# A change to a kernel

A Trainium2 kernel in raw Bass. Each change is traced through the code before it is run; then its result is given, and at the end why.

## The inputs

From the reference program:

~~~python
D_MODEL = 1024
BATCH = 1
SEQ = 512
DEPTH = 1
DEC_BATCH = 8
DEC_SEQ = 1
PAST_LEN = 1024
PAGE_SIZE = 128
POOL_WIDTH = 256
POOL_WINDOWS = (2, 4, 8, 16)
POOL_GROUPS = len(POOL_WINDOWS)
POOL_GROUP_DIM = POOL_WIDTH // POOL_GROUPS
POOL_BUF = max(POOL_WINDOWS) - 1
ATTN_HEADS = 6
HEAD_DIM = 64
ATTN_WIDTH = ATTN_HEADS * HEAD_DIM
DILATED = ((128, 1), (512, 4), (2048, 16))
ATTN_REACH = max(w for w, _ in DILATED)
ATTN_BLOCK = 128
CONV_WIDTH = D_MODEL - POOL_WIDTH - ATTN_WIDTH
CONV_KERNEL = 31
CONV_BUF = CONV_KERNEL - 1
MIX_WIDTH = POOL_WIDTH + ATTN_WIDTH + CONV_WIDTH
IN_PROJ_WIDTH = POOL_WIDTH + 3 * ATTN_WIDTH + 2 * CONV_WIDTH
N_EXPERTS = 32
TOP_K = 4
D_EXPERT = D_MODEL
SWIGLU_ALPHA = 1.702
SWIGLU_LIMIT = 7.0
MOE_BLOCK = 128
DEEPNORM_ALPHA = (2 * DEPTH) ** 0.25
DEEPNORM_BETA = (8 * DEPTH) ** -0.25
LN_EPS = 1e-5
kernel_name = "hymba_pool_dilated_conformer_moe_step"
~~~

The reference program's inputs, by name, type and shape:

~~~text
x_prompt: float32 [1, 512, 1024]
x_sample: float32 [8, 1, 1024]
state_pool: float32 [1, 8, 15, 256]
state_conv: float32 [1, 8, 30, 384]
cache_attn_k: float32 [1, 8, 1024, 6, 64]
cache_attn_v: float32 [1, 8, 1024, 6, 64]
w_in: float32 [1, 1024, 2176]
pool_w: float32 [1, 4, 64, 64]
pool_scale: float32 [1, 256]
conv_w: float32 [1, 31, 384]
conv_b: float32 [1, 384]
conv_ln_g: float32 [1, 384]
conv_ln_b: float32 [1, 384]
w_o: float32 [1, 1024, 1024]
ln1_g: float32 [1, 1024]
ln1_b: float32 [1, 1024]
router_w: float32 [1, 1024, 32]
router_b: float32 [1, 32]
expert_w_in: float32 [1, 32, 1024, 2048]
expert_b_in: float32 [1, 32, 2048]
expert_w_out: float32 [1, 32, 1024, 1024]
expert_b_out: float32 [1, 32, 1024]
ln2_g: float32 [1, 1024]
ln2_b: float32 [1, 1024]
~~~

## The kernel

This version passes the check below. Parts that the changes do not touch are left out, as marked.

~~~python
import math
from contextlib import ExitStack
import numpy as np
import concourse.bass as bass
from concourse import mybir
F32 = mybir.dt.float32
BF16 = mybir.dt.bfloat16
F16 = mybir.dt.float16
I32 = mybir.dt.int32
U32 = mybir.dt.uint32
ALU = mybir.AluOpType
ACT = mybir.ActivationFunctionType
AX = mybir.AxisListType
P = 128
D = 1024
KT = D // P
SEQ = 512
NS = 8
R = SEQ + NS
HALF = R // 2
NT = SEQ // P
POOLW, ATTW, CONVW = 256, 384, 384
NH, HD = 6, 64
# ... lines 24 to 30 left out
NE, TOPK = 32, 4
FF = 1024
# ... lines 33 to 38 left out
GS = 32
NQ = 4
QC = D // NQ
JG = 5
JR = JG * GS
MAXR = -(-R // GS)
MAXN = -(-R // JR)
MAXQ = JG * MAXN
MAXJ = NE + (TOPK * R - NE) // JR
# ... lines 48 to 52 left out
PAD0 = R + 4
ORDER = (0, 30, 10, 9, 15, 11, 22, 1, 25, 21, 24, 7, 18, 5, 17, 14, 23, 2, 28, 19, 4, 16, 12, 26, 8, 20, 3, 27, 6, 29, 13, 31)
def _columns(widths):
    at, out = 0, {}
# ... lines 57 to 60 left out
CONST, NCONST = _columns([
    ("ident", P), ("tri", P), ("ones", P), ("mean", P), ("invw", 2), ("cnt", 2 * PBUF), ("wmask", 2 * PBUF),
    ("spread", NH * NS), ("headof", NH), ("sbias", 2 * P + 1), ("gather", NS),
    ("diag", NH * NS), ("quarter", 1), ("part", NT + 1), ("tile0", NT + 1), ("exp", NE),
    ("over", MAXN), ("job", 1), ("step", MAXR - 1), ("stride", MAXR - 1), ("id32", GS), ("tie", NE), ("tie1", 1), ("place", NE), ("rowhead", NH), ("rowof", 2 * NS)])
CHAN, NCHAN = _columns([("taps", 3 * TAPS), ("cb", 3), ("cg", 3), ("cbeta", 3), ("ps", 2)])
# ... lines 67 to 77 left out
def constants():
    c = np.zeros((P, NCONST), np.float32)
    def put(name, a):
        lo, hi = CONST[name]
        a = np.asarray(a, np.float32)
        c[:a.shape[0], lo:hi] = a.reshape(a.shape[0], hi - lo)
# ... lines 84 to 102 left out
    put("part", np.tile(NQ * p[:, None], (1, NT + 1)))
    put("tile0", np.tile(NQ * P * np.arange(NT + 1), (P, 1)))
# ... lines 105 to 115 left out
    put("rowof", np.arange(NS)[None, None, :] == (np.arange(2)[:, None] * NQ + (p // GS)[:, None, None]))
    put("id32", (p[:, None] % GS == np.arange(GS)) & (p[:, None] < 3 * NE))
    return c
def empty_lists():
    return np.tile(np.array([NQ * PAD0, 0.0], np.float32), (GS, NE * MAXQ, 1))
# ... lines 121 to 141 left out
def attention_steps():
    steps, turns = [], []
    for n in range(NSTEPS + 2):
        steps += [name for name, at in SAMPLE_AT if at == n]
        steps += [f"rest{2 * i + h}" for i in REST_AT if REST_AT[i] == n for h in range(2)]
        steps += [f"part{c}" for c in PART_AT if PART_AT[c] == n]
# ... lines 148 to 155 left out
    at = {name: [("pair", i % 2)] for i, name in enumerate(FIRST_STEPS)}
# ... lines 157 to 170 left out
class Chain:
    def __init__(self, eng, sem, base=0):
        self.eng, self.sem, self.base, self.n = eng, sem, base, 0
    def mark(self, ins):
        self.n += 1
        ins.then_inc(self.sem, 1)
        return self.n
    def wait(self, n=None):
        self.eng.wait_ge(self.sem, self.base + (self.n if n is None else n))
    def do(self, ins):
        self.mark(ins)
        self.wait()
def layer(nc, xT, x_prompt, x_sample, pool_prefix, conv_prefix, state_pool, state_conv, cache_k, cache_v,
          w_in, pool_w, chan, w_o, ln1_g, ln1_b, router_w, router_b, e_in, e_brow, e_out, e_bout,
          ln2_g, ln2_b, consts, lists0, pbias,
          y_prompt, y_sample, p_pool, p_conv, p_k, p_v, s_pool, s_conv, s_k, s_v):
    x1_dram = nc.dram_tensor("x1_rows", [R, D], F32).ap()
    acc_dram = nc.dram_tensor("acc_rows", [R, D], F32).ap()
    q_dram = nc.dram_tensor("sample_queries", [NS, ATTW], F32).ap()
    lists_dram = nc.dram_tensor("list_rows", [GS, NE * MAXQ, 2], F32).ap()
    with ExitStack() as outer:
# ... lines 192 to 198 left out
        brow = keep("brow", [P, NQ, 2, QC], BF16)
        drow = keep("drow", [P, D], BF16)
        jobs = keep("jobs", [1, 6, NJT], I32)
        count = keep("job_count", [1, 1], I32)
        def C(name, rows=P):
            lo, hi = CONST[name]
            return cst[0:rows, lo:hi]
# ... lines 206 to 213 left out
def first_block(nc, o):
    xT, x_prompt, x_sample, w_in, w_o, cache_k, cache_v, state_pool, state_conv = (
        o[k] for k in "xT x_prompt x_sample w_in w_o cache_k cache_v state_pool state_conv".split())
    ring, lists, lists_in, more_lists_in, jobs, count, brow, drow, C, load_unit = (
        o[k] for k in "ring lists lists_in more_lists_in jobs count brow drow C load_unit".split())
# ... lines 219 to 223 left out
    def tiles_of(lo, hi):
        first = (lo - ATTN_IN) // P if lo >= ATTN_IN else (2 * CONVW + lo) // P
        return slice(first, first + (hi - lo) // P)
    pb = flat[:, 0:NH * SEQ].rearrange("p (h q) -> p h q", h=NH)
    sc0 = NH * SEQ
    sc = flat[:, sc0:sc0 + 4 * SEQ].rearrange("p (u h q) -> p u h q", u=2, h=2)
    pt0 = sc0 + 4 * SEQ
    assert pt0 <= KT * 2 * CONVW
    pt = flat[:, pt0:pt0 + 4 * SEQ].rearrange("p (u h q) -> p u h q", u=2, h=2)
    qb0 = pt0 + 4 * SEQ
    wo0 = qb0 + NS * ATTW
    hole = KT * PROJ
    def wo(k):
        at = hole if k == NPART - 1 else wo0 + (k if k < NPART - 1 else k - 1) * D
        return flat[:, at:at + D]
    kc0 = 6 * 4096 - NS * 2 * ATTW
    assert wo0 + (KT - 1) * D <= hole and hole + D <= kc0
    kc = flat[:, kc0:].rearrange("p (b t f) -> p b t f", b=NS, t=2)
    vc = kc
    with ExitStack() as ctx:
        def sb(name, shape, dt=F32):
            return ctx.enter_context(nc.sbuf_tensor(name, shape, dt))
        def bsem(name):
            return ctx.enter_context(nc.semaphore(name))
        xt = sb("xt", [P, KT, R])
        late = xt[:, :, :].rearrange("p k r -> p (k r)")
        l1g, l1b = late[:, 0:D], late[:, D:2 * D]
        x1t = late[:, 2 * D:4 * D].rearrange("p (u k r) -> p u k r", u=2, k=KT)
        mix = sb("mix", [P, KT, R])
        scr = mix[:, 2:4, :]
        scr2 = mix[:, 4:6, :]
        prod = mix[:, 2:4, :].rearrange("p a r -> p (a r)")[:, 0:2 * ATTW].rearrange("p (t f) -> p t f", t=2)
        up = sb("up", [P, 2, PBUF + R])
        qkv = sb("qkv", [P, 6 * R + 2 * FF])
# ... lines 258 to 265 stand in the diff
        cy = conv[:, 6 * R + 3 * CBUF:9 * R + 3 * CBUF].rearrange("p (i r) -> p i r", i=3)
        rst = u[:, 0, 0:R]
        x1 = conv[:, 0:NT * D].rearrange("p (u n) -> p u n", u=NT)
        qb = flat[:, qb0:qb0 + NS * ATTW].rearrange("p (s f) -> p s f", s=NS)
        ktok = sb("ktok", [P, 2, ATTW])
        row8 = sb("row8", [NS, D])
        ksam, qsam = row8[:, 0:ATTW], row8[:, ATTW:2 * ATTW]
        x1t4 = late[:, 3 * D:3 * D + KT * NS].rearrange("p (k r) -> p k r", k=KT)
        chan = sb("chan_sb", [P, NCHAN])
        pw = sb("pw", [P, 2, P])
        ppre = sb("ppre", [P, 2, NS, PBUF])
        cpre = sb("cpre", [P, 3, NS, CBUF])
        rw = sb("rw", [P, KT, NE])
        rb = sb("rb", [1, NE])
        st = sb("st", [NS + CBUF, POOLW + CONVW])
        ssc = up[:, 1, 2 * P:2 * P + 2 * NH * NS].rearrange("p (t c) -> p t c", t=2)
        s48 = sb("s48", [NH * NS, 2 * P + 1])
        tab = late[:, 2 * D:2 * D + 12 * NE].rearrange("p (k e) -> p k e", e=NE)
        above = late[:, 3 * D:3 * D + NE * MAXN].rearrange("p (e t) -> p e t", t=MAXN)
        fields = late[:, 2 * D + 12 * NE:2 * D + 12 * NE + 9]
        more = late[:, 2 * D + 13 * NE:2 * D + 13 * NE + JG - 1]
        jf = late[0:1, 2 * D + 14 * NE:2 * D + 14 * NE + 3 * P].rearrange("p (k b) -> p k b", k=3)
        placed = late[0:NE, 2 * D + 26 * NE:2 * D + 28 * NE].rearrange("p (k e) -> p k e", e=NE)
        beats = late[0:NE, 2 * D + 28 * NE:2 * D + 29 * NE]
        own = late[0:NE, 2 * D + 29 * NE:2 * D + 29 * NE + 4]
        jw = late[0:1, 2 * D + 30 * NE:2 * D + 30 * NE + NWORD]
        col48 = sb("col48", [NH * NS, 8])
        ps48 = conv[:, NT * D:NT * D + 2 * NS * GS].rearrange("p (t s c) -> p t s c", t=2, s=NS)
        weighed = late[:, 3 * D + P:3 * D + P + 2 * ATTW].rearrange("p (g f) -> p g f", g=2)
        dg48 = sb("dg48", [NH * NS, NH * NS])
        dnew = sb("dnew", [NS, NH, NS])
        sn = sb("sn", [NS, NH])
        negm = sb("negm", [P, 4, 2 * NSTEPS])
# ... lines 299 to 317 left out
        def chn(name):
            lo, hi = CHAN[name]
            return chan[:, lo:hi]
# ... lines 321 to 334 left out
        totals, total_column = bS[0][0:NE, 0:NE], bS[0][0:NE, NE:NE + 1]
        in_order = bS[1][:, 0:2 * NE]
        ld = {k: bsem(f"ld_{k}") for k in
              "xt_first xt_second xt2 gate0_first gate0_second a0 gate1 a1 gate2 a2 k q v pool cst chan pw ppre cpre rw rb kc vc pb wo wo2 l1 xr xr4 brow bout qb"
              .split()}
        pe_step = bsem("pe_step")
        pair_free = [bsem(f"pair_free{i}") for i in range(2)]
        half_free = [bsem(f"half_free{i}") for i in range(2)]
        zeroed = bsem("zeroed")
        copied = bsem("state_copied")
        stored = bsem("stored")
        k_stored = [bsem(f"k_stored{i}") for i in range(2)]
        conv_done = bsem("conv_done")
        centered = bsem("centered")
        squared = bsem("squared")
        z_done = bsem("z_done")
        rst_done = bsem("rst_done")
        var_ready = bsem("ln1_var_ready")
        rstd_ready = bsem("ln1_rstd_ready")
        swish = bsem("swish")
        conv_out = bsem("conv_out")
        pool_d = bsem("pool_d")
        scored = bsem("sample_scored")
        sn_done = bsem("new_scored")
        s_exp = bsem("sample_exp")
        s_neg = bsem("sample_negmax")
        s_prob = bsem("sample_prob")
        qk_done = bsem("qk_done")
        s_max = bsem("row_max")
        exp_done = bsem("exp_done")
        normed = bsem("normed")
        tr_done = [bsem(f"turned_in_psum{q}") for q in range(2)]
# ... lines 367 to 373 stand in the diff
        heads_kept = bsem("sample_heads_kept")
        probs_zero = bsem("sample_probs_zero")
        bf_ready = bsem("bf16_constants_ready")
        lg_done = bsem("lg_done")
        top_neg = bsem("top_neg")
        top_exp = bsem("top_exp")
        m_ready = bsem("members_ready")
        rank_done = bsem("rank_done")
# ... lines 382 to 388 stand in the diff
        ordered = bsem("counts_in_order")
        fields_ready = bsem("fields_ready")
        fields_turned = bsem("fields_turned")
        dve = bsem("dve_chain")
        act = bsem("act_chain")
        pool = bsem("pool_chain")
        def stepped(eng, name):
            eng.wait_ge(pe_step, STEP[name] + 1)
        def freed(name, n=0):
            kind, i = SLOTS[name][n][0]
            return pair_free[i] if kind == "pair" else half_free[i]
        def emptied(eng, name):
            for n, (_, nth) in enumerate(SLOTS[name]):
                eng.wait_ge(freed(name, n), nth + 1)
        def rows(i):
            return P if i < NT else NS
        def halves(ap):
            return ap.rearrange("p (h r) -> p h r", h=2)
        block = ctx.enter_context(nc.Block())
        @block.sync
        def _(sp):
            def proj_cols(name, lo, hi):
                sp.dma_start(wtile[:, tiles_of(lo, hi)], w_in[:, lo // P:hi // P]).then_inc(ld[name], 16)
            c0 = POOLW + 3 * ATTW
            gate0 = tiles_of(c0 + CONVW, c0 + CONVW + P)
            for name, ks in (("first", slice(0, KT // 2)), ("second", slice(KT // 2, KT))):
                sp.dma_start(xt[:, ks, 0:HALF], xT[:, ks, 0:HALF]).then_inc(ld[f"xt_{name}"], 16)
                sp.dma_start(wtile[:, gate0, ks], w_in[:, (c0 + CONVW) // P:(c0 + CONVW) // P + 1, ks]
                             ).then_inc(ld[f"gate0_{name}"], 16)
            sp.dma_start(xt[:, :, HALF:], xT[:, :, HALF:]).then_inc(ld["xt2"], 16)
            proj_cols("a0", c0, c0 + P)
            sp.dma_start(chan[:, :], o["chan"]).then_inc(ld["chan"], 16)
            for i in (1, 2):
                proj_cols(f"gate{i}", c0 + CONVW + i * P, c0 + CONVW + (i + 1) * P)
                proj_cols(f"a{i}", c0 + i * P, c0 + (i + 1) * P)
            proj_cols("pool", 0, POOLW)
            proj_cols("k", POOLW + ATTW, POOLW + 2 * ATTW)
            proj_cols("q", POOLW, POOLW + ATTW)
            proj_cols("v", POOLW + 2 * ATTW, POOLW + 3 * ATTW)
            for lo, hi, t, step in ((0, P, 0, 1), (0, 96, 1, 4), (96, P, 1, 16)):
                first = {1: PAST - P, 4: 512, 16: 0}[step]
# ... lines 430 to 435 stand in the diff
            keep_p, keep_c = PBUF, CBUF
            sp.dma_start(o["p_pool"][0, 0], st[0:keep_p, 0:POOLW]).then_inc(stored, 16)
            sp.dma_start(o["s_pool"][0, :, keep_p - 1], st[keep_p:keep_p + NS, 0:POOLW]).then_inc(stored, 16)
            sp.dma_start(o["p_conv"][0, 0], st[0:keep_c, POOLW:]).then_inc(stored, 16)
            sp.dma_start(o["s_conv"][0, :, keep_c - 1], st[keep_c:keep_c + NS, POOLW:]).then_inc(stored, 16)
            emptied(sp, "qs")
            sp.dma_start(q_dram, qsam).then_inc(q_sent, 16)
            sp.wait_ge(q_sent, 16)
            sp.dma_start(qb, q_dram.unsqueeze(0).broadcast_to([P, NS, ATTW])).then_inc(ld["qb"], 16)
            sp.dma_start(flat[:, wo0:wo0 + (NPART - 1) * D].rearrange("p (k n) -> p k n", n=D), w_o[:, 0:NPART - 1]).then_inc(ld["wo"], 16)
            sp.dma_start(wo(NPART - 1), w_o[:, NPART - 1]).then_inc(ld["wo"], 16)
            emptied(sp, "ks")
            sp.dma_start(o["s_k"][0, :, 0].rearrange("b h d -> b (h d)"), ksam).then_inc(k_stored[0], 16)
            def store_v(i):
                emptied(sp, f"v{i}")
                sp.dma_start(o["p_v"][0, 0, i * P:(i + 1) * P].rearrange("r h d -> r (h d)"), v[:, i]
                             ).then_inc(stored, 16)
            def store_k(i):
                emptied(sp, f"kt{i}")
                sp.dma_start(o["p_k"][0, 0, i * P:(i + 1) * P].rearrange("r h d -> r (h d)"), ktok[:, i % 2]
                             ).then_inc(k_stored[i % 2], 16)
            for i in range(NT):
                store_v(i)
                store_k(i)
                if i == 0:
                    sp.wait_ge(conv_out, 1)
                    sp.dma_start(x1, x_prompt[0].rearrange("(i p) n -> p i n", p=P)).then_inc(ld["xr"], 16)
            emptied(sp, f"v{NT}")
            sp.dma_start(o["s_v"][0, :, 0].rearrange("b h d -> b (h d)"), v[0:NS, NT]).then_inc(stored, 16)
            stepped(sp, f"v{NT}")
            sp.wait_ge(scored, 1)
            for lo, hi, t, step in ((0, P, 0, 1), (0, 96, 1, 4), (96, P, 1, 16)):
                first = {1: PAST - P, 4: 512, 16: 0}[step]
                sp.dma_start(vc[lo:hi, :, t, :],
                             cache_v[:, first:first + step * (hi - lo):step, :].rearrange("b p f -> p b f")
                             ).then_inc(ld["vc"], 16)
            sp.dma_start(flat[:, wo0 + (NPART - 1) * D:wo0 + (KT - 1) * D].rearrange("p (k n) -> p k n", n=D), w_o[:, NPART:]
                         ).then_inc(ld["wo2"], 16)
            sp.dma_start(l1g, o["ln1_g"].partition_broadcast(P)).then_inc(ld["l1"], 16)
            sp.dma_start(l1b, o["ln1_b"].partition_broadcast(P)).then_inc(ld["l1"], 16)
            load_unit(sp, 0, 4)
            sp.wait_ge(sn_done, 1)
            sp.wait_ge(k_stored[0], 48)
            sp.dma_start(row8[:, :], x_sample[:, 0]).then_inc(ld["xr4"], 16)
            stepped(sp, "sa")
            for j in range(9, UNITS):
                load_unit(sp, 0, j)
            stepped(sp, "part1")
            for j in (5, 6):
                load_unit(sp, 0, j)
            sp.wait_ge(qk_done, 2 * NSTEPS)
            sp.wait_ge(exp_done, 2 * NSTEPS)
            sp.wait_ge(normed, 2 * NSTEPS)
            sp.wait_ge(pv_done, NSTEPS)
            for j in range(4):
                load_unit(sp, 0, j)
            stepped(sp, "rest1")
            for j in (7, 8):
# ... lines 494 to 499 stand in the diff
                sp.dma_start(lists[c * GS:(c + 1) * GS, 0:NE * JG], lists_dram[:, 0:NE * JG]).then_inc(lists_in, 16)
            for c in range(NQ):
                sp.dma_start(lists[c * GS:(c + 1) * GS, NE * JG:], lists_dram[:, NE * JG:]).then_inc(more_lists_in, 16)
        @block.gpsimd
        def _(gp):
            ch = Chain(gp, pool)
            nc.gpsimd.memset(u[:, :, 0:CBUF], 0.0).then_inc(zeroed, 1)
# ... lines 507 to 538 stand in the diff
                    gp.wait_ge(copied, 48)
                for k in range(TOPK):
                    nc.gpsimd.indirect_dma_start(
                        out=lists_dram.rearrange("s q c -> (s q) c"),
# ... lines 543 to 561 stand in the diff
                list_rows(i, NTH[i])
        @block.scalar
        def _(a):
            def small_load(name, dst, src):
                a.dma_start(dst, src).then_inc(ld[name], 16)
            a.wait_ge(ld["xt2"], 16)
            small_load("cst", o["cst"][:, :], o["consts"])
            a.dma_start(lists_dram, o["lists0"]).then_inc(copied, 16)
            small_load("ppre", ppre[:, :, :, :], o["pool_prefix"])
            small_load("cpre", cpre[:, :, :, :], o["conv_prefix"])
            small_load("pw", pw[:, :, :], o["pool_w"])
            small_load("rw", rw[:, :, :], o["router_w"])
            small_load("rb", rb[:, :], o["router_b"])
            a.dma_start(o["s_pool"][0, :, 0:PBUF - 1], state_pool[0, :, 1:PBUF]).then_inc(copied, 16)
            a.dma_start(o["s_conv"][0, :, 0:CBUF - 1], state_conv[0, :, 1:CBUF]).then_inc(copied, 16)
            def evac(name, dst, src, scale=1.0, func=ACT.Copy):
                stepped(a, name)
                nc.scalar.activation(dst, src, func, scale=scale).then_inc(freed(name), 1)
            for i in range(3):
                evac(f"gate{i}", halves(sig[:, i]), bank(f"gate{i}")[:, :, 0:HALF], func=ACT.Sigmoid)
            def evac_v(i):
                evac(f"v{i}", v[0:rows(i), i], bank(f"v{i}")[0:rows(i), 0, 0:ATTW])
            def evac_kt(i):
                if i >= 2:
                    a.wait_ge(k_stored[i % 2], 32 if i % 2 == 0 else 16)
                evac(f"kt{i}", ktok[:, i % 2], bank(f"kt{i}")[:, 0, 0:ATTW])
            for i in range(2):
                evac(f"pool{i}", halves(up[:, i, PBUF:]), bank(f"pool{i}")[:, :, 0:HALF])
            stepped(a, "states")
            nc.scalar.activation(st[0:PBUF + NS, 0:POOLW], bank("states")[0:PBUF + NS, 0, 0:POOLW], ACT.Copy
                                 ).then_inc(act, 1)
            evac("states", st[:, POOLW:], bank("states")[0:CBUF + NS, 1, 0:CONVW])
            for i in range(3):
                evac(f"k{i}", halves(kT[:, i]), bank(f"k{i}")[:, :, 0:HALF])
            for i in range(3):
                evac(f"q{i}", halves(qT[:, i]), bank(f"q{i}")[:, :, 0:HALF], scale=-HD ** -0.5)
            evac("pw0", halves(mix[:, 0]), bank("pw0")[:, :, 0:HALF], scale=chn("ps")[:, 0:1])
            a.wait_ge(centered, 1)
            nc.scalar.activation(sig[:, :, :], cy[:, :, :], ACT.Square).then_inc(squared, 1)
            emptied(a, "var")
            nc.scalar.activation(rst, rst, ACT.Sqrt).then_inc(rst_done, 1)
            evac("pw1", halves(mix[:, 1]), bank("pw1")[:, :, 0:HALF], scale=chn("ps")[:, 1:2])
            evac("ks", ksam, bank("ks")[0:NS, 0, 0:ATTW])
            evac("qs", qsam, bank("qs")[0:NS, 0, 0:ATTW], scale=-1.0)
            for i in range(3):
# ... lines 607 to 613 stand in the diff
            stepped(a, f"v{NT}")
            for c in range(ATTW // P):
                ins = nc.scalar.activation(v[0:NS, NT, c * P:(c + 1) * P], bank(f"v{NT}")[c * GS:c * GS + NS, 0, 0:P], ACT.Copy)
            ins.then_inc(freed(f"v{NT}"), 1)
            def sample_softmax():
                a.wait_ge(s_neg, 1)
                nc.scalar.activation(s48[:, :], s48[:, :], ACT.Exp, bias=col48[:, 3:4], accum_out=col48[:, 4:5]
                                     ).then_inc(s_exp, 1)
            def keep_probs():
                stepped(a, "probs")
                a.wait_ge(probs_zero, 1)
                for t in range(2):
                    nc.scalar.activation(ps48[:, t, :, 0:NH], bank("probs")[:, t * NH * NS:(t + 1) * NH * NS].rearrange(
                        "p (s h) -> p s h", h=NH), ACT.Copy).then_inc(act, 1)
                evac("probs", dnew[:, :, :], bank("probs")[0:NS, 256:256 + NH * NS].rearrange("p (h b) -> p h b", h=NH))
            def keep_sample_values():
                stepped(a, "sy")
                nc.scalar.activation(mix[:, 2:5, SEQ:R], bank("sy")[:, 0:3 * NS].rearrange("p (g b) -> p g b", g=3), ACT.Copy
                                     ).then_inc(freed("sy"), 1)
            def ln1_root(i, nth):
                a.wait_ge(var_ready, nth)
                nc.scalar.activation(mv[0:rows(i), 3:4], mv[0:rows(i), 1:2], ACT.Sqrt).then_inc(rstd_ready, 1)
            def x1_store(i, nth):
                a.wait_ge(x1_ready, nth)
                src = x1[:, i] if i < NT else row8[:, :]
                a.dma_start(x1_dram[i * P:i * P + rows(i)], src).then_inc(x1_sent, 16)
                a.dma_start(acc_dram[i * P:i * P + rows(i)], src).then_inc(x1_sent, 16)
            def top_exps(i, nth):
                m = rows(i)
                a.wait_ge(top_neg, nth)
                nc.scalar.activation(tf[0:m, 4:8], top[0:m, 0:4], ACT.Exp, bias=tf[0:m, 8:9],
                                     accum_out=tf[0:m, 9:10]).then_inc(top_exp, 1)
# ... lines 646 to 658 left out
            def keep_values(n):
# ... lines 660 to 663 left out
                nc.scalar.activation(mix[:, 2 + hp, i * P:(i + 1) * P], pv[:, 0:P], ACT.Copy
# ... lines 665 to 711 left out
        def _(pe):
# ... lines 713 to 717 left out
            def project(name, lo, waits):
# ... lines 719 to 721 left out
                for h in range(2):
                    if name == "gate0" and h:
                        pe.wait_ge(ld["xt2"], 16)
                    for k in range(KT):
                        if name == "gate0" and not h and k % (KT // 2) == 0:
                            part = "second" if k else "first"
                            pe.wait_ge(ld[f"xt_{part}"], 16)
                            pe.wait_ge(ld[f"gate0_{part}"], 16)
                        mm = nc.tensor.matmul(b[:, h, 0:HALF], wtile[:, tiles_of(lo, lo + P).start, k],
# ... lines 731 to 742 left out
            for f in range(2):
                nc.tensor.transpose(b[0:PBUF + NS, 0, f * P:(f + 1) * P], up[:, f, SEQ:PBUF + R], C("ident"))
            for f in range(3):
                mm = nc.tensor.transpose(b[0:CBUF + NS, 1, f * P:(f + 1) * P], u[:, f, SEQ:CBUF + R], C("ident"))
# ... lines 747 to 774 left out
            for name, src in (("ks", kT), ("qs", qT)):
                b = begin(name)
                for f in range(3):
                    mm = nc.tensor.transpose(b[0:NS, 0, f * P:(f + 1) * P], src[:, f, SEQ:R], C("ident"))
# ... lines 779 to 797 left out
            for k in range(KT):
                for c in range(ATTW // P):
                    mm = nc.tensor.matmul(b[c * GS:c * GS + NS, 0, 0:P], xt[:, k, SEQ:R], wtile[:, first + c, k],
# ... lines 801 to 819 left out
            def sample_values():
# ... lines 821 to 823 left out
                for g in range(2):
                    for t in range(2):
                        for q in range(NQ):
                            s = g * NQ + q
                            nc.tensor.matmul(b[q * GS:(q + 1) * GS, g, 0:ATTW], ps48[:, t, s], vc[:, s, t],
                                             start=t == 0, stop=False, skip_group_check=True)
                    for q in range(NQ):
                        mm = nc.tensor.matmul(b[q * GS:q * GS + NH, g, 0:ATTW], dnew[:, :, g * NQ + q], v[0:NS, NT],
# ... lines 832 to 842 left out
            def out_part(c, n):
                i, h = divmod(c, 2)
                b = begin(f"part{c}")
# ... lines 846 to 848 left out
                for k in range(NPART):
                    mm = nc.tensor.matmul(b[:, :], mix[:, WO_ORDER[k], i * P:(i + 1) * P], wo(k)[:, h * 512:(h + 1) * 512],
                                          start=k == 0, stop=k == NPART - 1)
                mm.then_inc(pe_step, 1)
            def out_rest(i):
                for h in range(2):
                    b = begin(f"rest{2 * i + h}")
                    for k in range(NPART, KT):
                        pe.wait_ge(pv_kept, (NT - 1 - i) * NPAIR + k - NPART + 1)
                        mm = nc.tensor.matmul(b[:, :], mix[:, WO_ORDER[k], i * P:(i + 1) * P],
                                              wo(k)[:, h * 512:(h + 1) * 512], start=k == NPART, stop=k == KT - 1)
                    mm.then_inc(pe_step, 1)
            def out_sample():
# ... lines 862 to 864 left out
                for k in range(KT):
                    for c in range(NQ):
                        mm = nc.tensor.matmul(b[c * GS:c * GS + NS, 0:QC], mix[:, WO_ORDER[k], SEQ:R],
                                              wo(k)[:, c * QC:(c + 1) * QC], start=k == 0, stop=k == KT - 1,
# ... lines 869 to 892 left out
            def scores(n):
                i, hp = TILES[n // NPAIR], n % NPAIR
                w = (i + 1) * P
                for h in range(2):
                    lo = HD * h
                    if n >= 1:
                        pe.wait_ge(s_max, 2 * n - 1 + h)
                    nc.tensor.matmul(bS[h][:, 0:w], qT[lo:lo + HD, hp, i * P:(i + 1) * P], kT[lo:lo + HD, hp, 0:w],
# ... lines 901 to 1009 left out
        def _(d):
            V = nc.vector
            ch = Chain(d, dve)
            d.wait_ge(zeroed, 4)
# ... lines 1014 to 1018 left out
            def conv_taps(i, lo, hi):
                for t in range(lo, hi):
                    ch.wait()
# ... lines 1022 to 1046 left out
            ch.wait()
# ... lines 1048 to 1051 left out
            ch.wait()
            for i in range(3):
                ins = V.tensor_scalar(cy[:, i, SEQ:R], conv8[:, i], chn("cb")[:, i:i + 1], None, ALU.add)
# ... lines 1055 to 1057 left out
            def double(lo, i, src, dst, w):
                p = slice(lo, P)
# ... lines 1060 to 1069 left out
            for i in range(2):
                ch.mark(V.scalar_tensor_tensor(scr2[:, i, PBUF:SEQ], scr2[:, i, PBUF:SEQ], C("invw")[:, i:i + 1],
                                               up[:, i, 2 * PBUF:PBUF + SEQ], ALU.mult, ALU.subtract))
            ch.mark(V.tensor_tensor(scr2[:, :, 0:PBUF], scr[:, :, 0:PBUF], up[:, :, PBUF:2 * PBUF], ALU.subtract))
            wm = C("wmask").rearrange("p (i t) -> p i t", i=2)
            pre = scr[:, :, 0:NS * PBUF].rearrange("p i (b t) -> p i b t", b=NS)
            ch.wait()
            for i in range(2):
                ch.mark(V.tensor_tensor(pre[:, i], ppre[:, i], wm[:, i].unsqueeze(1).broadcast_to([P, NS, PBUF]), ALU.mult))
            ch.wait()
            ch.do(V.tensor_reduce(pool8[:, :, :], pre, AX.X, ALU.add))
            ch.do(V.tensor_tensor(pool8[:, :, :], pool8[:, :, :], up[:, :, PBUF + SEQ:], ALU.add))
            for i in range(2):
                ins = V.scalar_tensor_tensor(scr2[:, i, SEQ:R], pool8[:, i], C("invw")[:, i:i + 1],
                                             up[:, i, PBUF + SEQ:], ALU.mult, ALU.subtract)
                (ch.mark(ins) if i == 0 else ins.then_inc(pool_d, 1))
            stepped(d, "mean")
            d.wait_ge(conv_done, 1)
            for i in range(3):
                ins = V.tensor_tensor(halves(cy[:, i]), halves(cy[:, i]), bank("mean")[:, :, 0:HALF], ALU.subtract)
                (ch.mark(ins) if i < 2 else ins.then_inc(freed("mean"), 1))
            emptied(d, "mean")
            ch.wait()
            d.engine_nop().then_inc(centered, 1)
            def sample_scores(s):
                if s == 0:
                    d.wait_ge(ld["kc"], 48)
                    d.wait_ge(ld["qb"], 16)
                ch.do(V.tensor_tensor(prod, kc[:, s], qb[:, s].unsqueeze(1).broadcast_to([P, 2, ATTW]), ALU.mult))
                return V.tensor_reduce(ssc[:, :, s * NH:(s + 1) * NH], prod.rearrange("p t (h e) -> p t h e", e=HD),
                                       AX.X, ALU.add)
            stepped(d, "var")
            V.tensor_scalar(halves(rst), bank("var")[:, :, 0:HALF], EPS, None, ALU.add).then_inc(freed("var"), 1)
            d.wait_ge(rst_done, 1)
            ch.do(V.reciprocal(rst, rst))
            for i in range(3):
                V.tensor_tensor(cy[:, i], cy[:, i], rst, ALU.mult).then_inc(z_done, 1)
            stepped(d, "pw1")
            for i in range(3):
                d.wait_ge(swish, i + 1)
# ... lines 1110 to 1116 stand in the diff
            d.wait_ge(conv_out, 1)
            def new_key_scores():
                d.wait_ge(scored, 1)
                emptied(d, "ks")
                emptied(d, "qs")
                p8 = prod[0:NS, 0]
                ch.do(V.tensor_tensor(p8, qsam, ksam, ALU.mult))
                V.tensor_reduce(sn[:, :], p8.rearrange("p (h e) -> p h e", e=HD), AX.X, ALU.add).then_inc(sn_done, 1)
            def sample_max():
                stepped(d, "scored")
                ch.mark(V.tensor_tensor_reduce(dg48[:, 0:NH], bank("scored")[0:NH * NS, 0:NH], C("headof", NH * NS),
                                               1.0, 0.0, ALU.mult, ALU.add, col48[:, 0:1]))
                V.tensor_tensor_reduce(s48[:, 0:2 * P], bank("scored")[0:NH * NS, 256:256 + 2 * P],
                                       C("sbias", NH * NS)[:, 0:2 * P], 1.0, MASKED * 4, ALU.add, ALU.max,
                                       col48[:, 1:2]).then_inc(freed("scored"), 1)
                ch.wait()
                ch.do(V.tensor_tensor(s48[:, 2 * P:], col48[:, 0:1], C("sbias", NH * NS)[:, 2 * P:], ALU.add))
                emptied(d, "scored")
                ch.do(V.tensor_tensor(col48[:, 2:3], col48[:, 1:2], s48[:, 2 * P:], ALU.max))
                V.tensor_scalar(col48[:, 3:4], col48[:, 2:3], -1.0, None, ALU.mult).then_inc(s_neg, 1)
            def sample_normed():
                d.wait_ge(s_exp, 1)
                ch.do(V.reciprocal(col48[:, 5:6], col48[:, 4:5]))
                V.tensor_scalar(s48[:, :], s48[:, :], col48[:, 5:6], None, ALU.mult).then_inc(s_prob, 1)
                d.wait_ge(s_prob, 1)
                V.tensor_scalar(dg48[:, :], C("diag", NH * NS), s48[:, 2 * P:], None, ALU.mult).then_inc(s_prob, 1)
            def moments1(i):
                m = rows(i)
                xr = x1[:, i] if i < NT else row8[:, :]
                for h in range(2):
                    ch.mark(V.bn_stats(bn[0:m, h], xr[:, h * 512:(h + 1) * 512]))
                ch.wait()
                ch.do(V.bn_aggr(mv[0:m, 0:2], bn[0:m].rearrange("p h s -> p (h s)")))
                V.tensor_scalar(mv[0:m, 1:2], mv[0:m, 1:2], EPS, None, ALU.add).then_inc(var_ready, 1)
            def normal1(i):
# ... lines 1152 to 1155 left out
                ch.do(V.scalar_tensor_tensor(xr, xr, mv[0:m, 0:1], l1g[0:m], ALU.subtract, ALU.mult))
# ... lines 1157 to 1159 left out
            def sample_sum():
# ... lines 1161 to 1163 left out
                for c in range(NQ):
                    cols = slice(c * QC, (c + 1) * QC)
                    ins = V.scalar_tensor_tensor(row8[:, cols], row8[:, cols], ALPHA_N, b[c * GS:c * GS + NS, 0:QC],
                                                 ALU.mult, ALU.add)
                    (ch.mark(ins) if c < NQ - 1 else ins.then_inc(freed("wo4"), 1))
                ch.wait()
                emptied(d, "wo4")
            def part_sum(c):
                i, h = divmod(c, 2)
                stepped(d, f"part{c}")
# ... lines 1174 to 1176 left out
                V.scalar_tensor_tensor(xr, xr, ALPHA_N, bank(f"part{c}"), ALU.mult, ALU.add).then_inc(freed(f"part{c}"), 1)
            def rest_sum(i):
                for h in range(2):
                    stepped(d, f"rest{2 * i + h}")
                    emptied(d, f"part{2 * i + h}")
# ... lines 1182 to 1224 left out
            ch.mark(V.tensor_tensor(pairs[:, :, :, 0], C("part").unsqueeze(2).broadcast_to([P, NT + 1, TOPK]),
# ... lines 1226 to 1228 left out
            for s in range(NS):
                ins = sample_scores(s)
                ins.then_inc(scored, 1) if s == NS - 1 else ch.mark(ins)
                if s < NS - 1:
                    ch.wait()
# ... lines 1234 to 1310 left out
            def job_table():
# ... lines 1312 to 1342 left out
                ch.mark(V.tensor_tensor(fields[:, 5:6], C("job"), fields[:, 4:5], ALU.subtract))
# ... lines 1344 to 1378 left out
            ch.wait()
def moe_block(nc, o):
    ring, lists, lists_in, more_lists_in, brow, drow, jobs, count, C, sem, load_unit, unit_in = (
        o[k] for k in "ring lists lists_in more_lists_in brow drow jobs count C sem load_unit unit_in".split())
    x1_dram, acc_dram = o["x1_dram"], o["acc_dram"]
    x1_quarters = x1_dram.rearrange("r (c n) -> (r c) n", n=QC)
    with ExitStack() as ctx:
        def sb(name, shape, dt=F32):
            return ctx.enter_context(nc.sbuf_tensor(name, shape, dt))
        def bsem(name):
            return ctx.enter_context(nc.semaphore(name))
        xq = sb("xq", [P, 2, JG, QC])
        xgT = sb("xgT", [P, JG, KT, GS])
        hid = sb("hid", [P, JG, FT, GS])
        y = sb("y", [P, 2, 2, D])
        gg = sb("gg", [P, JG, QC])
        uu = sb("uu", [P, JG, QC])
        ss = sb("ss", [P, JG, QC])
# ... lines 1397 to 1401 left out
        l2g = sb("l2g", [P, D])
        l2b = sb("l2b", [P, D])
        fin = sb("fin", [P, NT + 1, D])
# ... lines 1405 to 1407 left out
        pu = ctx.enter_context(nc.psum_tensor("pu", [P, JG, 2, QC], F32))
        rest = ctx.enter_context(nc.psum_tensor("rest", [P, 3, 512], F32))
        flat = rest[:, :, :].rearrange("p b n -> p (b n)")
        py = flat[:, 0:JG * QC].rearrange("p (j n) -> p j n", n=QC)
# ... lines 1412 to 1486 left out
        def _(gp):
# ... lines 1488 to 1496 left out
            def gather(u, groups):
                def rows_of(j):
                    nc.gpsimd.indirect_dma_start(
                        out=xq[:, u % 2, j], out_offset=None, in_=x1_quarters,
                        in_offset=bass.IndirectOffsetOnAxis(ap=idx4[:, u % AHEAD, j:j + 1], axis=0),
                        bounds_check=NQ * R - 1, oob_is_err=False).then_inc(gathered, 16)
                each_group(groups, rows_of)
            def scatter(u, groups):
                def rows_of(j):
                    at = slice(j % NQ * GS, j % NQ * GS + GS)
                    nc.gpsimd.indirect_dma_start(
                        out=acc_dram, out_offset=bass.IndirectOffsetOnAxis(ap=row4[0:GS, u % AHEAD, j:j + 1], axis=0),
                        in_=y[at, u % 2, j // NQ], in_offset=None, compute_op=ALU.add,
                        bounds_check=R - 1, oob_is_err=False).then_inc(scattered, 16)
                each_group(groups, rows_of)
            gp.sem_inc(y_free, 3)
            for u in range(4):
                size = size_of(slice(u, u + 1))
# ... lines 1515 to 1520 left out
                if u >= 1:
                    done = before(slice(u, u + 1))
                    gp.wait_ge(gathered, 16 * done)
                    gp.sem_inc(gathers, 1)
# ... lines 1525 to 1527 left out
            size = size_of(slice(0, 1))
# ... lines 1529 to 1531 left out
            with gp.Fori(0, -(-MAXJ // AHEAD)) as t:
                def place(i):
                    u = AHEAD * t + i
                    with gp.If(u < last):
                        with gp.If(u + 3 < last):
# ... lines 1537 to 1540 left out
                            gp.sem_inc(gathers, 1)
# ... lines 1542 to 1544 left out
                        gp.sem_inc(y_free, 1)
                        gp.wait_ge(y_done, u + 3)
                        gp.sem_inc(gathers, 1)
# ... lines 1548 to 1554 left out
            gp.sem_inc(sums_done, 1)
# ... lines 1556 to 1560 left out
        def _(pe):
            def quarter(c):
                return slice(c * GS, (c + 1) * GS)
# ... lines 1564 to 1568 left out
            def up(groups, step):
                def bias(j):
                    for c in range(NQ):
                        nc.tensor.matmul(pu[quarter(c), j], chosen[:, :], brow[:, c],
                                         start=True, stop=False, skip_group_check=True)
                def unit(k, j):
                    w = ring[:, k].rearrange("p (a n) -> p a n", a=2)
                    for c in range(NQ):
                        mm = nc.tensor.matmul(pu[quarter(c), j], xgT[:, j, k], w[:, :, c * QC:(c + 1) * QC],
# ... lines 1578 to 1583 left out
            def down(groups, step):
                def unit(q, j):
                    w = ring[:, KT + q].rearrange("p (f n) -> p f n", f=2)
                    for f in range(2):
                        for c in range(NQ):
                            mm = nc.tensor.matmul(py[quarter(c), j], hid[:, j, 2 * q + f],
                                                  w[:, f, c * QC:(c + 1) * QC],
                                                  start=False, stop=q == FT // 2 - 1 and f == 1, skip_group_check=True)
                    return mm
                for b in range(3):
                    nc.tensor.matmul(rest[:, b, 0:1], brow[:, 0, 0, 0:P], zeros[:, :],
                                     start=True, stop=False, skip_group_check=True)
                pe.wait_ge(chosen_down_ready, step)
                def bias(j):
                    for c in range(NQ):
                        nc.tensor.matmul(py[quarter(c), j], chosen_down[:, :], drow[:, c * QC:(c + 1) * QC],
# ... lines 1600 to 1627 left out
        def _(a):
# ... lines 1629 to 1636 left out
            def results(u):
# ... lines 1638 to 1641 left out
                def side_by_side(j):
                    to = slice(j % NQ * GS, j % NQ * GS + GS)
                    for c in range(NQ):
                        of = slice(c * GS, (c + 1) * GS)
                        ins = nc.scalar.activation(
                            y[to, bass.ds(u % 2, 1), j // NQ, c * QC:(c + 1) * QC].rearrange("p o n -> p (o n)"),
                            py[of, j], ACT.Copy, scale=ring4[of, bass.ds((u % AHEAD) * JG + j, 1)])
                    return ins
                each_group(size, side_by_side).then_inc(y_done, 1)
            nc.scalar.activation(xq[:, 0].rearrange("p j n -> p (j n)").rearrange("p (a n) -> p a n", n=P),
                                 C("ones").unsqueeze(1).broadcast_to([P, JG * QC // P, P]), ACT.Copy, scale=0.0
                                 ).then_inc(xq_zero, 1)
            a.sem_inc(y_done, 2)
# ... lines 1655 to 1677 left out
        def _(d):
            V = nc.vector
            ch = Chain(d, dve)
# ... lines 1681 to 1694 left out
            d.sem_inc(hid_ready, 1)
            d.sem_inc(chosen_down_ready, 1)
            d.sem_inc(pu_read, 1)
            d.sem_inc(down_done, FT // 2)
            ch.mark(V.memset(zeros[:, :], 0.0))
            d.wait_ge(lists_in, 16 * NQ)
# ... lines 1701 to 1704 left out
            d.wait_ge(more_lists_in, 16 * NQ)
            for u in (1, 2):
                name_rows(ch, u, d.value_load(jobs[0:1, 2, u:u + 1], min_val=0, max_val=NE * MAXN - 1))
            turn_rows(0, through(slice(1, 2)))
            ch.wait()
            base, per_job = ch.n, 3
            last = job_count(d)
            with d.Fori(0, MAXJ // 2) as t:
                for half in range(2):
                    u = 2 * t + half
                    with d.If(u < last):
                        at = Chain(d, dve, base + per_job * u)
# ... lines 1717 to 1743 left out
            fc = Chain(d, sem("ln2_chain"))
            d.wait_ge(ln2_in, 32)
            def moments(n):
# ... lines 1747 to 1751 left out
                fc.wait()
# ... lines 1753 to 1776 left out
_OUTS = [(1, SEQ, D), (NS, 1, D), (1, 1, PBUF, POOLW), (1, 1, CBUF, CONVW), (1, 1, SEQ, NH, HD), (1, 1, SEQ, NH, HD),
         (1, NS, PBUF, POOLW), (1, NS, CBUF, CONVW), (1, NS, 1, NH, HD), (1, NS, 1, NH, HD)]
def lay_out(inputs):
# ... lines 1780 to 1784 left out
    for i in range(2 * 2):
        lo = (i % 2) * HD
        blocks[lo:lo + HD, i // 2, lo:lo + HD] = g["pool_w"][0, i]
    per_channel = [tiles(g["conv_w"][0].T, 3).reshape(P, -1)] + [
        tiles(g[k][0], n) for k, n in (("conv_b", 3), ("conv_ln_g", 3), ("conv_ln_b", 3), ("pool_scale", 2))]
    return {
# ... lines 1791 to 1799 left out
        "e_in": np.ascontiguousarray(np.swapaxes(g["expert_w_in"][0].reshape(NE, NQ, KT, GS, 2 * FF), 1, 2)
                                     ).reshape(NE, KT, P, 2 * FF), "e_brow": g["expert_b_in"][0],
        "e_out": np.ascontiguousarray(np.transpose(g["expert_w_out"][0].reshape(NE, NQ, FT // 2, 2, GS, D),
                                                   (0, 2, 1, 4, 3, 5))).reshape(NE, FT // 2, P, 2 * D),
        "e_bout": g["expert_b_out"],
# ... lines 1805 to 1821 left out
~~~

## The check

Each version is built for the chip and then run in the instruction-level simulator with its race detector on. The run must end, and the outputs must be finite and agree with the reference within bounds. A version can fail by a data race, a semaphore race, a deadlock, NaN or inf, wrong values, a read of memory that it has not written, or a refusal by the build. The simulator fills memory that was never written with NaN and refuses most reads of bytes that still belong to an earlier tile. The race detector takes semaphore waits and drains, with what follows from them, as order. Queue order serves between TensorE's matmuls and transposes, except in the row-tile case below; on another engine it does not order a compute instruction's write after an earlier compute instruction's read, whatever the distance. It also counts as data races, when nothing orders them, two engines on one PSUM bank and 32-partition quadrant, reads included; two matmuls from different row tiles of one tiling mode into one bank and quadrant; and two Pool instructions in which different Q7 cores both read or both write the same 16 partitions, the cores being counted from each operand's start partition. A wait on an engine's compute instruction covers its earlier compute instructions. Most reads of SBUF or PSUM bytes last written under another tensor's name are refused, padding included.

## Change 1, to the kernel above

~~~diff
--- before.py
+++ after.py
@@ -258,8 +258,8 @@
         qT = qkv[:, 0:3 * R].rearrange("p (i r) -> p i r", i=3)
         kT = qkv[:, 3 * R:6 * R].rearrange("p (i r) -> p i r", i=3)
         v = qkv[:, 6 * R:6 * R + (NT + 1) * ATTW].rearrange("p (i f) -> p i f", f=ATTW)
-        btok = qkv[:, 6 * R:]
-        otok = mix[:, 6:8, :].rearrange("p a r -> p (a r)")[:, 0:D]
+        btok = mix[:, 6:8, :].rearrange("p a r -> p (a r)")[:, 0:3 * QC]
+        parts = qkv[:, 6 * R:6 * R + 9 * QC // 2].bitcast(BF16).rearrange("p (k n) -> p k n", k=3)
         conv = sb("conv", [P, 3 * R + 3 * (CBUF + R) + 3 * R])
         sig = conv[:, 0:3 * R].rearrange("p (i r) -> p i r", i=3)
         u = conv[:, 3 * R:6 * R + 3 * CBUF].rearrange("p (i r) -> p i r", i=3)
@@ -367,7 +367,6 @@
         tr_kept = [bsem(f"turned_kept{q}") for q in range(2)]
         pv_done = bsem("pv_done")
         pv_kept = bsem("pv_kept")
-        drow_ready = bsem("drow_ready")
         x1_ready = bsem("x1_ready")
         x1_sent = bsem("x1_sent")
         q_sent = bsem("sample_queries_sent")
@@ -382,7 +381,8 @@
         counted = bsem("counted")
         small_read = bsem("logits_or_ranks_read")
         split = bsem("bias_split_steps")
-        brow_ready = bsem("brow_ready")
+        split_ready = bsem("bias_split_ready")
+        bias_rows = bsem("bias_rows_in_place")
         placed_in_lists = bsem("placed_in_lists")
         listed = bsem("listed")
         placed_ready = bsem("placed_ready")
@@ -430,6 +430,14 @@
                 sp.dma_start(kc[lo:hi, :, t, :],
                              cache_k[:, first:first + step * (hi - lo):step, :].rearrange("b p f -> p b f")
                              ).then_inc(ld["kc"], 16)
+            sp.wait_ge(split_ready, 1)
+            for part in range(3):
+                to = slice(part * NE, (part + 1) * NE)
+                for c in range(NQ):
+                    of = slice(c * NE, (c + 1) * NE)
+                    sp.dma_start(brow[to, c].rearrange("p a n -> p (a n)"), parts[of, part, 0:2 * QC]
+                                 ).then_inc(bias_rows, 16)
+                    sp.dma_start(drow[to, c * QC:(c + 1) * QC], parts[of, part, 2 * QC:]).then_inc(bias_rows, 16)
             stepped(sp, "a2")
             sp.dma_start(pb, o["pbias"]).then_inc(ld["pb"], 16)
             emptied(sp, "states")
@@ -494,6 +502,7 @@
                 load_unit(sp, 0, j)
             sp.wait_ge(stored, 16 * (NT + 1 + 4))
             sp.wait_ge(copied, 48)
+            sp.wait_ge(bias_rows, 2 + 16 * 6 * NQ)
             sp.wait_ge(k_stored[1], 32)
             sp.wait_ge(listed, 16 * TOPK * (NT + 1))
             for c in (0, 2):
@@ -507,32 +516,25 @@
             nc.gpsimd.memset(up[:, :, 0:PBUF], 0.0).then_inc(zeroed, 1)
             nc.gpsimd.memset(memb[:, :, :], 0.0).then_inc(zeroed, 1)
             nc.gpsimd.memset(chosen4[:, :, :], 0.0).then_inc(zeroed, 1)
-            gp.wait_ge(ld["xt2"], 16)
+            for c in range(NQ):
+                gp.dma_start(btok[c * NE:(c + 1) * NE, 0:2 * QC].rearrange("p (a n) -> p a n", a=2),
+                             o["e_brow"].rearrange("e (a c n) -> e c a n", a=2, c=NQ)[:, c]).then_inc(ld["brow"], 16)
+            for c in range(NQ):
+                gp.dma_start(btok[c * NE:(c + 1) * NE, 2 * QC:3 * QC], o["e_bout"][0][:, c * QC:(c + 1) * QC]
+                             ).then_inc(ld["bout"], 16)
+            sp_ch = Chain(gp, split)
+            gp.wait_ge(zeroed, 4)
+            nc.gpsimd.memset(brow[3 * NE:, :, :, :], 0.0).then_inc(bias_rows, 1)
+            gp.wait_ge(bias_rows, 1)
+            nc.gpsimd.memset(drow[3 * NE:, :], 0.0).then_inc(bias_rows, 1)
+            gp.wait_ge(bias_rows, 2)
+            gp.wait_ge(ld["brow"], 16 * NQ)
+            gp.wait_ge(ld["bout"], 16 * NQ)
             for part in range(3):
-                gp.dma_start(btok[part * NE:(part + 1) * NE], o["e_brow"]).then_inc(ld["brow"], 16)
-            for part in range(3):
-                gp.dma_start(otok[part * NE:(part + 1) * NE], o["e_bout"][0]).then_inc(ld["bout"], 16)
-            gp.wait_ge(zeroed, 4)
-            sp_ch = Chain(gp, split)
-            sp_ch.do(nc.gpsimd.memset(brow[:, :, :, :], 0.0))
-            gp.wait_ge(ld["brow"], 48)
-            by_quarter = lambda lo, hi: btok[lo:hi].rearrange("p (a c n) -> p c a n", a=2, c=NQ)
-            def keep_high(lo, hi):
-                for c in range(NQ):
-                    sp_ch.mark(nc.gpsimd.tensor_copy(brow[lo:hi, c], by_quarter(lo, hi)[:, c]))
-                sp_ch.wait()
-            def take_off(lo, hi):
-                for c in range(NQ):
-                    sp_ch.mark(nc.gpsimd.tensor_tensor(by_quarter(lo, hi)[:, c], by_quarter(lo, hi)[:, c],
-                                                       brow[lo:hi, c], ALU.subtract))
-                sp_ch.wait()
-            keep_high(0, 3 * NE)
-            for part in (1, 2):
-                take_off(part * NE, (part + 1) * NE)
-                keep_high(part * NE, (part + 1) * NE)
-            take_off(2 * NE, 3 * NE)
-            keep_high(2 * NE, 3 * NE)
-            gp.sem_inc(brow_ready, 1)
+                sp_ch.do(nc.gpsimd.tensor_copy(parts[:, part], btok[:, :]))
+                if part < 2:
+                    sp_ch.do(nc.gpsimd.tensor_tensor(btok[:, :], btok[:, :], parts[:, part], ALU.subtract))
+            gp.sem_inc(split_ready, 1)
             def list_rows(i, nth):
                 gp.wait_ge(placed_in_lists, nth)
                 if nth == 1:
@@ -543,19 +545,6 @@
                         out_offset=bass.IndirectOffsetOnAxis(ap=spots[0:rows(i), i, k:k + 1], axis=0),
                         in_=pairs[0:rows(i), i, k], in_offset=None,
                         bounds_check=GS * NE * MAXQ - 1, oob_is_err=False).then_inc(listed, 16)
-            gp.wait_ge(ld["bout"], 48)
-            def keep_high_out(lo, hi):
-                sp_ch.do(nc.gpsimd.tensor_copy(drow[lo:hi], otok[lo:hi]))
-            def take_off_out(lo, hi):
-                sp_ch.do(nc.gpsimd.tensor_tensor(otok[lo:hi], otok[lo:hi], drow[lo:hi], ALU.subtract))
-            sp_ch.do(nc.gpsimd.memset(drow[:, :], 0.0))
-            keep_high_out(0, 3 * NE)
-            for part in (1, 2):
-                take_off_out(part * NE, (part + 1) * NE)
-                keep_high_out(part * NE, (part + 1) * NE)
-            take_off_out(2 * NE, 3 * NE)
-            keep_high_out(2 * NE, 3 * NE)
-            gp.sem_inc(drow_ready, 1)
             gp.wait_ge(conv_out, 1)
             nc.gpsimd.memset(ps48[:, :, :, :], 0.0).then_inc(probs_zero, 1)
             for i in (NT,) + TILES:
@@ -607,7 +596,7 @@
                 a.wait_ge(z_done, i + 1)
                 nc.scalar.activation(sig[:, i], cy[:, i], ACT.Sigmoid, scale=chn("cg")[:, i:i + 1],
                                      bias=chn("cbeta")[:, i:i + 1]).then_inc(swish, 1)
-            a.wait_ge(brow_ready, 1)
+            a.wait_ge(bias_rows, 2 + 16 * 6 * NQ)
             for i in range(NT):
                 evac_v(i)
                 evac_kt(i)
@@ -1110,7 +1099,7 @@
                 ch.mark(V.tensor_scalar(cy[:, i], cy[:, i], chn("cg")[:, i:i + 1], chn("cbeta")[:, i:i + 1],
                                         ALU.mult, ALU.add))
             ch.wait()
-            d.wait_ge(drow_ready, 1)
+            d.wait_ge(split_ready, 1)
             for i in range(3):
                 ins = V.tensor_tensor(mix[:, 5 + i], cy[:, i], sig[:, i], ALU.mult)
                 (ch.mark(ins) if i < 2 else ins.then_inc(conv_out, 1))
~~~

### Trace

1. Hunks in diff order.
 - Views: `btok` moves to `mix[:, 6:8]` flattened, columns 0:768. `otok` goes. `parts` is a BF16 view of `qkv` columns 6R to 6R+1152.
 - Semaphores: `drow_ready` and `brow_ready` go; `split_ready` and `bias_rows` come.
 - SP: a wait on `split_ready`, then 3 x 4 x 2 DMAs from `parts` into `brow` and `drow`, after the `kc` loads.
 - SP tail: a wait on `bias_rows`.
 - Pool: 8 loads into `btok`, memsets of partitions 96:128 of `brow` and `drow`, then the split on 128 partitions, then `split_ready`.
 - Pool: the old `drow` split goes.
 - ACT: `brow_ready` becomes `bias_rows` at 2 + 16*6*NQ.
 - DVE: `drow_ready` becomes `split_ready`.

2. Sizes. `mix[:, 6:8, :]` flattens to 2*520 = 1040 columns, so `0:3 * QC` = 768 fits. `9 * QC // 2` = 1152 fp32 words are 2304 BF16 elements = 3 x 768, so `k=3` divides evenly. The `qkv` tail has 2*FF = 2048 words and 1152 fit. The offset 3120 words is aligned for both dtypes. No tensor is added, and the semaphore count stays level at two out, two in.

3. Loads. `e_brow` is [32, 2048], and `"e (a c n) -> e c a n"` with a=2, c=4 gives n=256. `[:, c]` is [32, 2, 256], matching `btok[c*32:(c+1)*32, 0:512]` seen as `p a n`. `o["e_bout"][0][:, c*256:(c+1)*256]` is [32, 256] into columns 512:768. For c=3 the partitions are 96:128. The four quarters fill all 128 partitions and all 768 columns, so the full-width copy reads no unwritten byte. Both sides are fp32, no cast. Each semaphore reaches 64, and the waits are `16 * NQ` = 64, the full count.

4. Can dropping `gp.wait_ge(ld["xt2"], 16)` expose a buffer? The loads write only `mix`; `xt` is a separate tensor. At that point nothing printed has touched `mix[:, 6:8]`: `scr` is slots 2:4, `scr2` 4:6, `prod` 2:4, and the pool results are slots 0 and 1. The first printed writer of slots 6 and 7 is `V.tensor_tensor(mix[:, 5 + i], ...)`, now behind `d.wait_ge(split_ready, 1)`. The last Pool instruction on `btok` is the part 2 copy, waited for by `sp_ch.do` before the `sem_inc`. This closes.

5. Pool cores. The memset of `brow[3 * NE:]` starts at partition 96, so cores 0 and 1 (counted from the start) write partitions that cores 6 and 7 wrote in the 128-partition memsets. Are they ordered? `gp.wait_ge(zeroed, 4)` stands before it and needs all four earlier memsets. The `drow` memset uses the same cores and also waits for `bias_rows` 1. The full-width `tensor_copy` follows, where cores 6 and 7 write 96:128 again, and `gp.wait_ge(bias_rows, 2)` stands between. The Trainium skill's GPSIMD page says that consecutive Pool instructions are not a barrier between cores, so these waits are needed, and each is present.

6. The split. Part 0: `parts[:, 0]` = bf16(b), waited, and `btok` -= `parts[:, 0]`, waited. Part 1: bf16 of the remainder, waited, then subtracted, waited. Part 2: a copy only, waited. `split` reaches 5, with each wait at the number just marked. The old rows gave the same three terms: high at rows 0:32, middle at 32:64, low at 64:96. The subtraction takes fp32 and bf16 inputs in SBUF and writes fp32 exactly over its first input, element for element; nothing is in PSUM, as Pool requires.

7. The DMAs. For part=0, c=0: `brow[0:32, 0]` as [32, 512] from `parts[0:32, 0, 0:512]`, and `drow[0:32, 0:256]` from `parts[0:32, 0, 512:768]`. For part=1, c=2: `to` = 32:64, `of` = 64:96, so `brow[32 + e, 2, a, n]` gets the middle term of b[e, a, 2, n], the layout `by_quarter` gave. Last, part=2, c=3: `to` = 64:96, `of` = 96:128, `drow` columns 768:1024. Source and destination are both BF16, so an SP queue needs no cast. Destinations are disjoint from each other and from the memset rows 96:128. Together rows 0:96 and 96:128 cover both tensors, so matmuls that read all of `brow[:, c]` or `drow` meet written bytes.

8. Does SP see finished `parts`? `sp.wait_ge(split_ready, 1)` has one producer, after all five waited instructions. Pool also waited for both memsets before it.

9. Count on `bias_rows`. The memsets give 1 + 1 and the DMAs 24 x 16 = 384, total 386. `2 + 16 * 6 * NQ` = 2 + 384 = 386. Can the Pool waits at 1 and 2 be met by DMA increments? No DMA is issued before `split_ready`, which Pool raises after those waits. Wait 1 sees only the `brow` memset, because the `drow` memset is issued after it. Wait 2 needs both. The waits at 386 need every increment, so early engine completions cannot satisfy them.

10. One semaphore carries both compute and DMA increments. The Trainium skill's DMA page says to dedicate a semaphore to DMA, to have it 0 at first DMA use and to wait for multiples of 16. Here it is 2 at first use and the wait is 386. By arithmetic and order the waits are sound, but this departs from that rule. Whether the builder enforces it is not shown, so it stays as a residual risk.

11. `parts` overlaps `v`: `v` starts at the same column, and 1152 words are v rows 0, 1 and 2. The writers `evac_v(0..3)` on ACT come after `a.wait_ge(bias_rows, 386)`, so all DMA reads have ended. The v{NT} copies come later on the same engine, after that same wait. `kT` and `qT` end at column 6R, so the k and q evacuations that may run during the split do not touch it.

12. Deadlock? Pool needs `zeroed`, its own memsets and its own loads only. SP reaches the new wait after issuing input loads and the `kc` loads; Pool needs nothing from SP there. ACT and DVE wait further on, and none of `split_ready`'s producers depends on them. SP delays the `pb` load, but the 24 DMAs before it wait only for Pool. No cycle.

13. Removed blocks. The `drow` memset and split went with `drow_ready`; its printed waiter is replaced. `brow_ready`'s printed waiter on ACT is replaced too. Pool's later `ps48` memset keeps its own `conv_out` wait, and it writes other bytes from partition 0 with matching cores. Any further use of the removed names in left-out lines is not visible.

14. End of the block. `sp.wait_ge(bias_rows, 386)` makes SP hold the `brow` and `drow` writes complete before the last `lists` loads, and ACT waited for the same count. The memsets are inside the count, so the moe matmuls read after landed data.

15. Weighing. Values, extents and counts agree. The riskiest new access is the DMA read of `parts` under the later writes of `v`, closed by `a.wait_ge(bias_rows, 2 + 16 * 6 * NQ)`. Next is the partition-96 memset against Pool's other cores, closed by the waits on `zeroed` and `bias_rows`. The mixed semaphore is the one open point, and nothing printed makes it fail. The forecast is that the version passes.

Verdict before the run: it passes the check (chance of passing: 85 in 100).

### Result

The version passed the check.

## Why change 1 passed

A near version failed with a data race:

~~~text
RaceCondition: Serialization hazard (Pool instruction with Q7 core 6 writing SBUF partitions 96-111 then Pool instruction with Q7 core 0 writing SBUF partitions 96-111): the earlier instruction is Pool instruction #8 and engine Pool is only synchronized with Pool instructions through #4 when the current instruction issues; two Q7 cores both reading, or both writing, the same 16 SBUF partitions at the same time can corrupt data and hang the Pool engine (seen on trn2 hardware). Make the Pool engine wait for the earlier instruction's completion before it issues the current one.
Earlier instruction:
[cut]
~~~

From that version to this one:

~~~diff
--- before.py
+++ after.py
@@ -524,6 +524,9 @@
                              ).then_inc(ld["bout"], 16)
             sp_ch = Chain(gp, split)
+            gp.wait_ge(zeroed, 4)
             nc.gpsimd.memset(brow[3 * NE:, :, :, :], 0.0).then_inc(bias_rows, 1)
+            gp.wait_ge(bias_rows, 1)
             nc.gpsimd.memset(drow[3 * NE:, :], 0.0).then_inc(bias_rows, 1)
+            gp.wait_ge(bias_rows, 2)
             gp.wait_ge(ld["brow"], 16 * NQ)
             gp.wait_ge(ld["bout"], 16 * NQ)
~~~

The easiest place to break was the first partition-96 memset, `nc.gpsimd.memset(brow[3 * NE:, :, :, :], 0.0)`. Its operand starts at partition 96, so Q7 core 0 writes 96-111. In a full-width memset before it, core 6 writes those partitions. The line that keeps this right is `gp.wait_ge(zeroed, 4)`, needing all four earlier memsets.

The near version lacked that line and both `bias_rows` waits. Its message names core 6 writing 96-111, then core 0 writing them, with Pool synchronised only through #4 while the earlier instruction is #8. The pair is likely one of the `zeroed` memsets and the `brow` memset; the message does not name the tensors.

The reverse change of cores, from the partition-96 memsets to the full-width `tensor_copy` into `parts`, is closed by `gp.wait_ge(bias_rows, 2)`. A version lacking only that wait was not run.

The deciding rule, two cores both writing the same 16 partitions, comes from the check's description and the message. The Trainium skill's GPSIMD page supports the base: consecutive Pool instructions are no barrier.

The other new hazard, `v` overwriting `parts`, is closed by `a.wait_ge(bias_rows, 2 + 16 * 6 * NQ)`: 2 + 384 = 386, every increment.

The trace in hindsight. Step 5 decided it: it counted cores from partition 96 and found the waits on both changes of cores. One claim there is false, "these waits are needed, and each is present": `gp.wait_ge(bias_rows, 1)` separates two memsets that both start at 96, so cores 0 and 1 keep the same partitions, and `zeroed` already covers the earlier ones. Step 5 also leans on the GPSIMD page, whose worked case is a read of another core's write; write against write rests on the check and message. The pass settles step 10's doubt for builder and simulator only: a semaphore at 2 before its first DMA still departs from the DMA page, chip not run. Step 13 left unprinted uses of the removed names open; the build shows no such use stops it.

To carry over. When a Pool memset or copy is narrowed to start at a nonzero partition, recount the Q7 cores from that start and check for a completion wait both before it and before the next full-width Pool instruction.
